# A change to a kernel

A Trainium2 kernel in raw Bass. Each change is traced through the code before it is run; then its result is given, and at the end why.

## The inputs

From the reference program:

~~~python
D_MODEL = 1024
BATCH = 1
SEQ = 2048
DEPTH = 1
DEC_BATCH = 1
DEC_SEQ = 32
PAST_LEN = 1024
CHUNK = 64
D_MIX = D_MODEL
ML_HEADS = 4
ML_DIM = 128
ML_WIDTH = ML_HEADS * ML_DIM
SB_HEADS = 8
SB_DIM = 64
SB_WIDTH = SB_HEADS * SB_DIM
Q_BLOCK = 128
D_FF = 2816
CONV_W = 3
EPS = 1e-6
SPLIT_SIZES = (ML_WIDTH, ML_WIDTH, ML_WIDTH, ML_WIDTH, ML_HEADS, ML_HEADS, SB_WIDTH, SB_WIDTH, SB_WIDTH)
D_IN = 4 * ML_WIDTH + 2 * ML_HEADS + 3 * SB_WIDTH
kernel_name = "hymba_mlstm_stickbreaking_convffn_step"
_drawn_inputs = setup_inputs
def setup_inputs(seed: int = 0) -> dict:
    key = jax.random.key(seed)
    ks = jax.random.split(key, 32)
    nrm = lambda k, shape: jax.random.normal(k, shape, jnp.float32)
    return {
        "x_prompt": nrm(ks[0], (BATCH, SEQ, D_MODEL)),
        "x_sample": nrm(ks[1], (DEC_BATCH, DEC_SEQ, D_MODEL)),
        "c_prompt": nrm(ks[2], (BATCH, D_MODEL)),
        "c_sample": nrm(ks[3], (DEC_BATCH, D_MODEL)),
        "state_mlstm_c": 0.1 * nrm(ks[4], (DEPTH, DEC_BATCH, ML_HEADS, ML_DIM, ML_DIM)),
        "state_mlstm_n": 0.5 * nrm(ks[5], (DEPTH, DEC_BATCH, ML_HEADS, ML_DIM)),
        "state_mlstm_m": 0.5 * nrm(ks[6], (DEPTH, DEC_BATCH, ML_HEADS)),
        "cache_sb_k": nrm(ks[7], (DEPTH, DEC_BATCH, PAST_LEN, SB_HEADS, SB_DIM)),
        "cache_sb_v": nrm(ks[8], (DEPTH, DEC_BATCH, PAST_LEN, SB_HEADS, SB_DIM)),
        "state_ffn_conv": nrm(ks[9], (DEPTH, DEC_BATCH, CONV_W - 1, 2 * D_FF)),
        "w_ada": 0.5 * D_MODEL ** -0.5 * nrm(ks[10], (DEPTH, D_MODEL, 6 * D_MODEL)),
        "b_ada": 0.01 * nrm(ks[11], (DEPTH, 6 * D_MODEL)),
        "norm1_w": 1.0 + 0.02 * nrm(ks[12], (DEPTH, D_MODEL)),
        "w_in": D_MODEL ** -0.5 * nrm(ks[13], (DEPTH, D_MODEL, D_IN)),
        "b_ig": 0.1 * nrm(ks[14], (DEPTH, ML_HEADS)),
        "b_fg": 3.0 + 0.5 * nrm(ks[15], (DEPTH, ML_HEADS)),
        "ml_norm_w": 1.0 + 0.02 * nrm(ks[16], (DEPTH, ML_HEADS, ML_DIM)),
        "sb_q_norm_w": 1.0 + 0.02 * nrm(ks[17], (DEPTH, SB_DIM)),
        "sb_k_norm_w": 1.0 + 0.02 * nrm(ks[18], (DEPTH, SB_DIM)),
        "sb_out_norm_w": 1.0 + 0.02 * nrm(ks[19], (DEPTH, SB_WIDTH)),
        "w_out": D_MIX ** -0.5 * nrm(ks[20], (DEPTH, D_MIX, D_MODEL)),
        "norm2_w": 1.0 + 0.02 * nrm(ks[21], (DEPTH, D_MODEL)),
        "w_up": D_MODEL ** -0.5 * nrm(ks[22], (DEPTH, D_MODEL, 2 * D_FF)),
        "w_conv": CONV_W ** -0.5 * nrm(ks[23], (DEPTH, CONV_W, 2 * D_FF)),
        "b_conv": 0.01 * nrm(ks[24], (DEPTH, 2 * D_FF)),
        "w_down": D_FF ** -0.5 * nrm(ks[25], (DEPTH, D_FF, D_MODEL)),
    }
def setup_inputs(seed=0):
    import zlib
    import numpy as np
    out = dict(_drawn_inputs(seed))
    spreads = {}
    factors = {'cache_sb_k': 4.362,
     'b_fg': 2.693,
     'ml_norm_w': 8.0,
     'sb_q_norm_w': 8.0,
     'sb_k_norm_w': 2.823,
     'sb_out_norm_w': 8.0,
     'norm2_w': 2.784,
     'b_conv': 8.0}
    for name, (base, spread) in spreads.items():
        noise = np.random.default_rng([zlib.crc32(name.encode()), seed]).standard_normal(out[name].shape)
        drawn = base * np.exp(spread * noise) if base else spread * noise
        out[name] = __import__('jax').numpy.asarray(drawn.astype(out[name].dtype))
    for name, factor in factors.items():
        out[name] = (out[name] * factor).astype(out[name].dtype)
    return out
~~~

## The kernel

This version passes the check below. Parts that the changes do not touch are left out, as marked.

~~~python
from contextlib import ExitStack
import numpy as np
import concourse.bass as bass
from concourse import mybir
F32 = mybir.dt.float32
F32R = mybir.dt.float32r
ACT = mybir.ActivationFunctionType
ALU = mybir.AluOpType
AX = mybir.AxisListType
P = 128
D = 1024
KD = D // P
# ... lines 13 to 17 left out
SH, SD = 8, 64
W5 = 512
FF = 2816
NF = FF // P
# ... lines 22 to 54 left out
def sbuf(nc, ctx, name, shape, dt=F32):
    return ctx.enter_context(nc.sbuf_tensor(name, shape, dt))
def psum(nc, ctx, name, shape):
    return ctx.enter_context(nc.psum_tensor(name, shape, F32))
class Turn:
    def __init__(self, t, j, q):
        self.t, self.j, self.q, self.u = t, j, q, j % 2
    def ahead(self, n):
# ... lines 63 to 73 left out
def front(k, c, gc, dec):
# ... lines 75 to 80 left out
    NR, NW, NS, NB, NX = 2, 12, 3, 4, 3
# ... lines 82 to 90 left out
    x_in = [k.sem(f"x_loaded{n}") for n in range(NX)]
# ... lines 92 to 94 left out
    w_high, w_low, w_used, summed, taken = k.sems("w_high", "w_low", "w_used", "projected", "psum_taken")
# ... lines 96 to 110 left out
    with ExitStack() as s:
        with ExitStack() as early:
            h_plain = [sbuf(nc, early, f"h1_plain{n}", [P, KD, TOK]) for n in range(2)]
            xs = sbuf(nc, early, "px", [P, NX + 1, D])
# ... lines 115 to 122 left out
        nw = sbuf(nc, s, "pnw", [P, 2, SD])
        st = sbuf(nc, s, "pst", [P, NX, 3])
# ... lines 125 to 138 left out
        acc = psum(nc, s, "pacc", [P, NB, W5])
        R = psum(nc, s, "pR", [P, 4, W5])
# ... lines 141 to 143 left out
        x = lambda t: xs[:, t % NX]
        junk = xs[:, NX]
# ... lines 146 to 155 left out
        end_a, end_b, end_m, before = (row[0:1, 0:HN].rearrange("o (h n) -> o h n", n=NT) for row in (FG, AB, LF, W1))
# ... lines 157 to 166 left out
        def _(sp):
            def load_x(t):
                at_least(sp, x_turned, t - NX + 1)
                sp.dma_start(x(t), d["x_all"][tok(t), :]).then_inc(x_in[t % NX], 16)
            def load_w(q):
                g, kk = divmod(q, KD)
                at_least(sp, w_low, q - NR + 1)
# ... lines 174 to 182 left out
            for t in range(NX):
# ... lines 184 to 191 left out
            for t in range(NT):
                if t + NX < NT:
                    load_x(t + NX)
# ... lines 195 to 211 left out
        def _(act):
            copy = lambda to, at: nc.scalar.activation(to, at, ACT.Copy)
            def spread(t):
                act.wait_ge(x_in[t % NX], 16 * (t // NX) + 16)
                at_least(act, x_scaled, t - NX + 1)
                nc.scalar.activation(junk, x(t), ACT.Square, accum_out=st[:, t % NX, 0:1]).then_inc(squared, 1)
                act.wait_ge(squared, t + 1)
                nc.scalar.activation(st[:, t % NX, 1:2], st[:, t % NX, 0:1], ACT.Sqrt, bias=c["eps"][:],
                                     scale=1.0 / D).then_inc(std1_ready, 1)
            def split(q):
# ... lines 222 to 230 left out
                copy(weight(q, 0), raw[:, q % NR]).then_inc(w_high, 1)
# ... lines 232 to 249 left out
            def std(m):
                act.wait_ge(reduced, m + 1)
                nc.scalar.activation(nst[:, m % 2, 1], nst[:, m % 2, 0], ACT.Sqrt, bias=c["eps"][:],
                                     scale=1.0 / SD).then_inc(std_ready, 1)
# ... lines 254 to 280 left out
            for t in range(NX):
# ... lines 282 to 287 left out
            spread(NX)
# ... lines 289 to 318 left out
        def _(dve):
            v = nc.vector
            def scale_rows(t):
                dve.wait_ge(std1_ready, t + 1)
                v.reciprocal(st[:, t % NX, 2:3], st[:, t % NX, 1:2]).then_inc(rstd1_ready, 1)
                dve.wait_ge(rstd1_ready, t + 1)
                v.tensor_scalar(x(t), x(t), st[:, t % NX, 2:3], None, ALU.mult).then_inc(x_scaled, 1)
# ... lines 326 to 385 left out
            def norm(m):
                n = FIRST + m
                part = stage[:, n % NS]
                heads = part.rearrange("p (h e) -> p h e", e=SD)
# ... lines 390 to 392 left out
                v.tensor_reduce(nst[:, m % 2, 0], sq[:, m % 2].rearrange("p (h e) -> p h e", e=SD), AX.X,
# ... lines 394 to 397 left out
                v.tensor_tensor(heads, heads, nst[:, m % 2, 2].unsqueeze(2).to_broadcast([P, SH, SD]),
# ... lines 399 to 401 left out
                v.tensor_tensor(heads, heads, nw[:, g:g + 1, :].to_broadcast([P, SH, SD]), ALU.mult).then_inc(weighted, 1)
            dve.wait_ge(sig_ready, 1)
            v.tensor_tensor(c["silu_c"][:], cT[:], sg[:], ALU.mult).then_inc(silu_ready, 1)
            for t in range(NX):
# ... lines 406 to 427 left out
            for n, (a, w) in enumerate(spans):
# ... lines 429 to 437 left out
            v.tensor_scalar(nw[:, 0], nw[:, 0], SD ** -0.5, None, ALU.mult).then_inc(q_scaled, 1)
# ... lines 439 to 446 left out
        def _(pool):
            g_ = nc.gpsimd
            def split_low(q):
                pool.wait_ge(w_high, q + 1)
                g_.tensor_tensor(weight(q, 1), raw[:, q % NR], weight(q, 0).bitcast(F32), ALU.subtract).then_inc(w_low, 1)
# ... lines 452 to 454 left out
            def store_gates():
                for n, (a, w) in enumerate(spans):
# ... lines 457 to 531 left out
        def _(pe):
# ... lines 533 to 552 left out
            def project(n):
# ... lines 554 to 557 left out
                for kk in range(KD):
                    q = g * KD + kk
                    if t == 0:
                        pe.wait_ge(w_low, q + 1)
                    for part, (h, w) in enumerate(((hH, 0), (hL, 0), (hH, 1))):
# ... lines 563 to 567 left out
            def gates():
# ... lines 569 to 571 left out
                for n, (a, w) in enumerate(spans):
                    at_least(pe, gates_taken, n - 3)
                    for kk in range(KD):
                        for part, (wt, h) in enumerate(((wgH, hH), (wgH, hL), (wgL, hH))):
# ... lines 576 to 585 left out
            def turn_weights():
                pe.wait_ge(w_ready, 3)
                for q, row in enumerate((W0, W1, W2)):
# ... lines 589 to 592 left out
            def turn(m):
# ... lines 594 to 602 left out
            modulate()
            for t in range(NT):
                project(t)
                if t + 2 < NT:
                    turn_x(t + 2)
            gates()
            for g in range(1, NG):
                for t in range(NT):
                    project(g * NT + t)
                    m = g * NT + t - FIRST
                    if 0 <= m - 2 < NN * NT:
                        turn(m - 2)
                    if (g, t) == (2, 7):
                        turn_ends()
                    if (g, t) == (2, 10):
                        turn_before()
                    if (g, t) == (3, 1):
                        turn_weights()
def attention(k, c):
    nc, d = k.nc, k.d
    W4, NPB1 = 4, NPB + 1
    PROMPT, SAMPLE, KEYS, QUERIES = range(4)
    heads = [[(PROMPT, h, i, g) for i in range(NPT) for g in reversed(range(i // W4 + 1))] for h in range(SH)]
    PER = len(heads[0])
    aside = [(QUERIES, 0, 0, 0)] + [(KEYS, b, 0, 0) for b in range(NPB1)]
    for n, item in enumerate(aside):
        heads[1].insert(5 * n + 2, item)
    heads[3] = [(SAMPLE, half, NPB, g) for half in range(2) for g in reversed(range(NPB // W4 + 1))] + heads[3]
    items = [item for head in heads for item in head]
    N = len(items)
    scored = [n for n in range(N) if items[n][0] in (PROMPT, SAMPLE)]
    rank = {n: m for m, n in enumerate(scored)}
    M = len(scored)
    tops = [m for m in range(M) if items[scored[m]][3] == items[scored[m]][2] // W4]
    row_of = [sum(t <= m for t in tops) - 1 for m in range(M)]
# ... lines 638 to 644 stand in the diff
    (edge_set, nought_set, z_ready, pass_ready, stop_ready, left_ready, w_ready, turned, av_done, o_taken, past_k_in, past_v_in,
     sample_set, sample_stored) = k.sems(
        "edge_set", "nought_set", "z_ready", "pass_ready", "stop_ready", "left_ready", "weight_ready", "weight_turned",
        "av_done", "o_taken", "past_k_loaded", "past_v_loaded", "sample_tiles_set", "sample_stored")
    taken = [k.sem("turned_taken_by_act"), k.sem("turned_taken_by_dve")]
    stored = [k.sem(f"o_stored{n}") for n in range(RO)]
    with ExitStack() as s:
        Q = sbuf(nc, s, "aq", [P, 2, 2, SEQ], F32R)
        K = sbuf(nc, s, "ak", [P, 2, SEQ], F32R)
        V = sbuf(nc, s, "av", [P, 2, NPT, SD])
        B = sbuf(nc, s, "aB", [P, RB, W5])
        S = sbuf(nc, s, "aS", [P, RS, W5])
        C = sbuf(nc, s, "aC", [P, RC, SEQ + 1])
        A = sbuf(nc, s, "aA", [P, RA, W5])
        of = sbuf(nc, s, "aof", [P, RO, SD])
        xq = sbuf(nc, s, "bxq", [P, W5])
        xk = sbuf(nc, s, "bxk", [P, NPB1, W5])
        qs = sbuf(nc, s, "bq", [P, SH // 2, P])
        ks = sbuf(nc, s, "bk", [P, SH // 2, NPB1 * P])
        vs = sbuf(nc, s, "bv", [P, NPB1, W5])
        far_s = sbuf(nc, s, "bfar", [P, 4, DEC], F32R)
        ofs = sbuf(nc, s, "bof", [P, 2, 4 * SD])
# ... lines 667 to 673 stand in the diff
            kind, a, i, g = items[n]
            return range(W4 * g, min(W4 * g + W4, i + 1))
        def width(n):
            return len(blocks(n)) * P
        def row(n):
            return row_of[rank[n]]
        def top(n):
            return rank[n] in tops
        def last(n):
            return rank[n] in last_of
        def prompt_row(n):
            kind, h, i, g = items[n]
            return h * NPT + i
        def part(ring, depth, n):
            return ring[:, rank[n] % depth, 0:width(n)]
        def left(n):
            kind, a, i, g = items[n]
            at = SEQ - (i + 1) * P + W4 * g * P
            return C[:, row(n) % RC], at, at + width(n)
        def scores(op, n):
            if n in rank:
                op(n, rank[n])
        def every(op, n):
            if 0 <= n < N:
                op(n)
        steps = range(-4, N + 7)
        @block.sync
        def _(sp):
            def load_part(h, at, sem):
                b = h % 2
                for dst, which, flip in ((K[:, b], 1, 0), (Q[:, b, 0], 0, 0), (Q[:, b, 1], 0, 1)):
                    for half in range(2):
                        sp.dma_start(dst[half * SD:(half + 1) * SD, at].bitcast(F32), d["qk_T"][which, half ^ flip, h, :, at]
                                     ).then_inc(sem, 16)
            def load(h):
# ... lines 709 to 719 left out
            def load_values(h):
                b = h % 2
                sp.dma_start(V[:, b], d["proj_out"][3, 0:SEQ, h * SD:(h + 1) * SD]
# ... lines 723 to 731 left out
            def store(n):
# ... lines 733 to 735 left out
                if kind == PROMPT:
                    p = prompt_row(n) % RO
                    sp.dma_start(d["o_d"][tok(i), h * SD:(h + 1) * SD], of[:, p]).then_inc(stored[p], 16)
                else:
                    for j in range(4):
                        at = (4 * h + j) * SD
                        sp.dma_start(d["o_d"][SEQ:SEQ + DEC, at:at + SD],
                                     ofs[j * DEC:(j + 1) * DEC, h, j * SD:(j + 1) * SD]).then_inc(sample_stored, 16)
# ... lines 744 to 752 left out
            for n in range(RO):
                sp.wait_ge(stored[n], 16 * SH * NPT // RO)
            sp.wait_ge(sample_stored, 16 * 9)
        def take(eng, copy, n):
            eng.wait_ge(turned, n + 1)
            kind, a, i, g = items[n]
            if kind == KEYS:
                op = copy(ks[:, :, a * P:(a + 1) * P], X[:, n % NX].rearrange("p (j t) -> p j t", t=P))
            elif kind == QUERIES:
                eng.wait_ge(sample_set, 3)
                for e in range(2):
                    rows = slice(e * SD, (e + 1) * SD)
                    for j in range(2):
                        at = j * (P + 2 * DEC) + e * DEC
                        op = copy(qs[rows].rearrange("p (g j) t -> p g (j t)", g=2)[:, :, at:at + DEC],
                                  X[rows, n % NX].rearrange("p (g j t) -> p g j t", g=2, j=2)[:, :, j, 0:DEC])
            else:
                at_least(eng, av_done, rank[n] - RA + 1)
                op = copy(part(A, RA, n), X[:, n % NX, 0:width(n)])
            op.then_inc(taken[n % 2], 1)
        @block.scalar
        def _(act):
            def passing(n, m):
                act.wait_ge(z_ready, m + 1)
                at_least(act, left_ready, m - RB + 1)
                nc.scalar.activation(part(B, RB, n), part(Z, NZ, n), ACT.Sigmoid, scale=-1.0).then_inc(pass_ready, 1)
            def stopping(n, m):
                if m >= RS:
                    act.wait_ge(turned, scored[m - RS] + 1)
                nc.scalar.activation(part(S, RS, n), part(Z, NZ, n), ACT.Sigmoid).then_inc(stop_ready, 1)
# ... lines 783 to 785 left out
            for n in steps:
                scores(passing, n + 2)
                scores(stopping, n + 2)
                every(take_even, n - 4)
        @block.vector
        def _(dve):
            v = nc.vector
            def passed(n, m):
# ... lines 794 to 796 left out
                if row(n) >= RC:
                    dve.wait_ge(w_ready, last_of[row(n) - RC] + 1)
                v.tensor_tensor_scan(buf[:, a:b][:, ::-1], part(B, RB, n)[:, ::-1], nought[:, 0:width(n)],
# ... lines 800 to 803 left out
            def out(n, m):
# ... lines 805 to 808 left out
                if kind == PROMPT:
                    p = prompt_row(n)
                    at_least(dve, stored[p % RO], 16 * (p // RO))
                    v.tensor_copy(of[:, p % RO], O[:, row(n) % 2, 0:SD]).then_inc(o_taken, 1)
                else:
                    v.tensor_copy(ofs[:, h], O[:, row(n) % 2, 0:4 * SD]).then_inc(o_taken, 1)
# ... lines 815 to 817 left out
            for n in steps:
                scores(passed, n)
                every(take_odd, n - 4)
                scores(out, n - 7)
        @block.gpsimd
        def _(pool):
# ... lines 824 to 828 left out
            for m, n in enumerate(scored):
# ... lines 830 to 832 left out
                at = part(S, RS, n)
                nc.gpsimd.tensor_tensor(at, at, buf[:, a + 1:b + 1], ALU.mult).then_inc(w_ready, 1)
        @block.tensor
        def _(pe):
            def z(n, m):
                kind, h, i, g = items[n]
                to = part(Z, NZ, n)
                span = slice(g * W5, g * W5 + width(n))
                if kind == PROMPT:
# ... lines 842 to 846 left out
                    at_least(pe, stop_ready, m - NZ + 1)
# ... lines 848 to 850 left out
                else:
                    for u in range(2):
                        pe.wait_ge(taken[u], max(x for x in range(N) if items[x][0] in (KEYS, QUERIES) and x % 2 == u) // 2 + 1)
                    at_least(pe, stop_ready, m - NZ + 1)
                    for j in range(2):
                        mm = nc.tensor.matmul(to, qs[:, 2 * h + j], ks[:, 2 * h + j, span], start=(j == 0), stop=(j == 1),
                                              skip_group_check=True)
                if top(n):
                    far = c["far_r"][:] if kind == PROMPT else far_s[:].rearrange("p j t -> p (j t)")
                    mm = nc.tensor.matmul(to[:, width(n) - P:], far, c["ident_r"][:], start=False, stop=True,
                                          skip_group_check=True)
                mm.then_inc(z_ready, 1)
            def turn(n):
                kind, a, i, g = items[n]
                if kind in (KEYS, QUERIES):
                    pe.wait_ge(past_k_in, 48)
                    src, parts = (xk[:, a] if kind == KEYS else xq), 4
                else:
                    pe.wait_ge(w_ready, rank[n] + 1)
                    src, parts = part(S, RS, n), len(blocks(n))
                if n >= NX:
                    pe.wait_ge(taken[n % 2], n // 2)
                for j in range(parts):
                    mm = nc.tensor.transpose(X[:, n % NX, j * P:(j + 1) * P], src[:, j * P:(j + 1) * P], c["ident"][:])
                mm.then_inc(turned, 1)
            def av(n, m):
                kind, h, i, g = items[n]
                r = row(n)
                pe.wait_ge(taken[n % 2], n // 2 + 1)
                if top(n):
                    at_least(pe, o_taken, r - 1)
                    if kind == SAMPLE:
                        pe.wait_ge(past_v_in, 32)
                    elif i == 0:
                        pe.wait_ge(v_in[h % 2], 16 * (h // 2 + 1))
                weight = part(A, RA, n)
                for j, b in enumerate(blocks(n)):
                    value = V[:, h % 2, b] if kind == PROMPT else vs[:, b, h * 4 * SD:(h + 1) * 4 * SD]
                    mm = nc.tensor.matmul(O[:, r % 2, 0:SD if kind == PROMPT else 4 * SD], weight[:, j * P:(j + 1) * P], value,
# ... lines 890 to 899 stand in the diff
    qkv_in = [k.sem("qkv_loaded0"), k.sem("qkv_loaded1")]
    ug_in = [k.sem("ug_loaded0"), k.sem("ug_loaded1")]
    stored = [k.sem("h_stored0"), k.sem("h_stored1")]
    (ones_ready, state_in, k_scaled, q_weighted, v_ready, vw_ready, turned, q_taken, k_taken, qw_taken, d_ready, s_ready,
     dm_ready, w_ready, sw_ready, num_ready, u_ready, decayed, c_ready, dn_ready, ab_ready, fl_ready, rd_ready, h_ready,
     c_stored) = k.sems(
        "ones_ready", "state_loaded", "k_scaled", "q_weighted", "v_ready", "v_weighted", "qk_turned", "q_taken", "k_taken",
        "qw_taken", "exponent_ready", "scores_ready", "exponent_masked", "weights_ready", "scores_weighted",
        "numerator_ready", "update_ready", "memory_decayed", "memory_ready", "den_ready", "den_abs", "den_floored",
        "den_inverse", "h_ready", "memory_stored")
    w_in = [k.sem("w_ada_loaded0"), k.sem("w_ada_loaded1")]
    w_out_in = k.sem("w_out_loaded")
    bias_in, mod_psum, mod_ready, mod_turned, mod_row, mod_stored, plus_one, scale_ready = k.sems(
        "bias_loaded", "mod_summed", "mod_ready", "mod_turned", "mod_row_ready", "mod_stored", "scale_plus_one", "scale_ready")
    NM = 6 * KD - NMOD
    with ExitStack() as s:
        wa = sbuf(nc, s, "mwa", [P, 2, KD, 2 * P])
        mod_rows = sbuf(nc, s, "mmod_rows", [2, NM * P])
        bias = sbuf(nc, s, "mbias", [2, NM * P])
        pm = psum(nc, s, "mpm", [P, W5])
        x = sbuf(nc, s, "mx", [P, 2, 3, MH, MD])
        LG = sbuf(nc, s, "mLG", [2, 2, MH, P])
        RU = sbuf(nc, s, "mRU", [2, 2, MH, P])
        ks = sbuf(nc, s, "mks", [P, 2, MH, MD])
        qw = sbuf(nc, s, "mqw", [P, 2, MH, MD])
        VI = sbuf(nc, s, "mVI", [P, 2, MH, MA])
        VU = sbuf(nc, s, "mVU", [P, 2, MH, MA])
        T = sbuf(nc, s, "mT", [P, 2, 3, MH, P])
        DM = sbuf(nc, s, "mDM", [P, MH, P])
        WX = sbuf(nc, s, "mWX", [P, MH, P])
        SW = sbuf(nc, s, "mSW", [P, 2, MH, P])
        C = [sbuf(nc, s, "mC0", [P, MH, MA]), sbuf(nc, s, "mC1", [P, MH, MA])]
        dn = sbuf(nc, s, "mdn", [P, 4, MH])
        H = sbuf(nc, s, "mH", [P, 2, MH, MD])
        pT = psum(nc, s, "mpT", [P, 3, W5])
        pD = psum(nc, s, "mpD", [P, W5])
        pS = psum(nc, s, "mpS", [P, W5])
        pN = psum(nc, s, "mpN", [P, 2, W5])
# ... lines 938 to 1085 left out
        def _(pe):
            t_ = nc.tensor
            def turn(chunk):
# ... lines 1089 to 1099 left out
                for n, src in enumerate((x[:, u, 0], qw[:, u], ks[:, u])):
# ... lines 1101 to 1111 left out
            def scores(chunk):
                t, u, r = chunk
                pe.wait_ge(q_taken, t + 1)
                pe.wait_ge(k_taken, t + 1)
                at_least(pe, sw_ready, t)
                for h in range(MH):
                    mm = t_.matmul(pS[:, h * P:(h + 1) * P], T[:, u, 2, h], T[:, u, 0, h], start=(h == 0), stop=True,
                                   skip_group_check=True)
                mm.then_inc(s_ready, 1)
# ... lines 1121 to 1149 left out
            def slot(chunk, nxt):
                turn(nxt)
                numerator(chunk)
                scores(nxt)
                update(chunk)
                modulate(chunk)
            chunks(pe, lambda i: (turn(i), scores(i)), slot, lambda i: (numerator(i), update(i)))
# ... lines 1157 to 1161 left out
def output_projection(k, c, raw):
# ... lines 1163 to 1166 left out
    w_low = [k.sem("w_low_even"), k.sem("w_low_odd")]
# ... lines 1168 to 1171 left out
    (w_high, rows_in, summed, std_ready, rstd_ready, normed, weighted, y_ready, turned,
     y_high, y_low, mix_ready, gated, x1_ready) = k.sems(
        "w_high", "rows_loaded", "squares_summed", "std_ready", "rstd_ready",
        "normed", "weighted", "y_ready", "y_turned", "y_high", "y_low", "mix_ready", "gated", "x1_ready")
    with ExitStack() as s:
# ... lines 1177 to 1191 left out
        pT = psum(nc, s, "epT", [P, D])
        xT = psum(nc, s, "exT", [P, D])
        acc = psum(nc, s, "eacc", [P, 2, D])
# ... lines 1195 to 1202 left out
        def weights_split(eng, kk):
            eng.wait_ge(w_high, kk + 1)
            (nc.gpsimd if kk % 2 == 0 else nc.vector).tensor_tensor(
                wL[:, kk], raw[:, kk], wH[:, kk].bitcast(F32), ALU.subtract).then_inc(w_low[kk % 2], 1)
        @block.sync
        def _(sp):
# ... lines 1209 to 1220 left out
            def slot(i):
                residual(i)
                if i.within(3):
                    load(i.ahead(3))
# ... lines 1225 to 1228 left out
        def _(pool):
            for kk in range(0, KD, 2):
                weights_split(pool, kk)
            def store(i):
                pool.wait_ge(x1_ready, i.t + 1)
                pool.dma_start(d["x1_d"][tok(i.t), :], mix[:, i.u]).then_inc(stored[i.u], 16)
                if not first(i):
                    store_h2(i.ahead(-1))
# ... lines 1237 to 1246 left out
        def _(act):
            for kk in range(KD):
                nc.scalar.activation(wH[:, kk], raw[:, kk], ACT.Copy).then_inc(w_high, 1)
# ... lines 1250 to 1282 left out
            def slot(i):
                if i.within(2):
                    high(i.ahead(2))
                squares(i)
                if i.within(3):
                    spread(i.ahead(3))
                scale_rows(i)
                if not first(i):
                    shift(i.ahead(-1))
# ... lines 1292 to 1298 left out
        def _(dve):
# ... lines 1300 to 1330 left out
            def slot(i):
                if i.within(2):
                    norm(i.ahead(2))
                finish(i)
                if i.within(2):
                    low(i.ahead(2))
                invert(i)
                if not first(i):
                    shift(i.ahead(-1))
# ... lines 1340 to 1355 left out
        def _(pe):
            def turn(i):
# ... lines 1358 to 1363 left out
            def slot(i):
                pe.wait_ge(y_low, i.t + 1)
                at_least(pe, gated, i.t - 1)
                for half in range(2):
                    cols = slice(half * W5, (half + 1) * W5)
                    for kk in range(KD):
                        if isinstance(i.t, int) and i.t == 0 and half == 0:
                            pe.wait_ge(w_low[kk % 2], kk // 2 + 1)
                        for n, (a, w) in enumerate(((yH, wH), (yL, wH), (yH, wL))):
# ... lines 1373 to 1375 left out
                if i.within(2):
                    turn(i.ahead(2))
                if not first(i):
                    turn_x1(i.ahead(-1))
# ... lines 1380 to 1386 left out
            turn(Turn(0, 0, 0))
            turn(Turn(1, 1, 0))
            turns_of_four(pe, slot)
            turn_x1(final)
def ffn(k, c):
    nc, d = k.nc, k.d
    NV = 5
# ... lines 1394 to 1396 left out
    LAST = NF - 1
    Q0 = NV * 2 * LAST
# ... lines 1399 to 1402 left out
    ALL_UP = NV * 2 * NF
    ROWS = (18, 19, *range(12), 20, 21, *range(12, 18))
    NR = 8
# ... lines 1406 to 1408 left out
    TILE = 2 * NF * P
# ... lines 1410 to 1416 left out
    (h_high, h_low, w_high, w_low, up_done, up_taken, consts_in, zeroed, first_tap, second_tap, conv_done, silu_ready, act_ready,
     kept, turned, ends_taken, ends_stored, history_set, stored, early_stored) = k.sems(
        "h2_high", "h2_low", "w_up_high", "w_up_low", "up_done", "up_taken", "constants_loaded", "zeroed", "first_tap",
# ... lines 1420 to 1425 left out
    with ExitStack() as s:
# ... lines 1427 to 1445 left out
            ring5 = sbuf(nc, over, "dring", [P, 5, W5])
        U = sbuf(nc, s, "fU", [P, 2, NU])
        V = sbuf(nc, s, "fV", [P, 2, SEQ + DEC])
        cw = sbuf(nc, s, "fcw", [P, 2 * NF, 3])
        cb = sbuf(nc, s, "fcb", [P, 2 * NF])
        cs = sbuf(nc, s, "fcs", [P, 2 * NF, 2])
        ends = sbuf(nc, s, "fends", [P, 2, 2, 2 * NF])
        ends_t = sbuf(nc, s, "fends_t", [4 * NF, 2, P])
        acc = psum(nc, s, "facc", [P, NV, W5])
        down_acc = psum(nc, s, "dacc", [P, 2, W5])
        block = s.enter_context(nc.Block())
        hH = [h[:, w, 0] for w in range(NV)]
        hL = [h[:, w, 1] for w in range(NV)]
        tile_of = lambda ap: ap.rearrange("p (s n e) -> p s n e", s=2, e=P)
        split_tiles = lambda at, last: [tile_of(at[2][:, 0:TILE]), tile_of(at[4][:, 0:TILE]), tile_of(last[:])]
        acts, acts_plain = split_tiles(freed, third), split_tiles(freed_plain, third_plain)
        ring = [ring5[:, n] for n in range(5)] + [freed_plain[4][:, TILE + n * W5:TILE + (n + 1) * W5] for n in range(2)]
        ring.append(freed_plain[3][:, 12 * W5:13 * W5])
        def row_at(at, kk18, kk):
            if kk < 18:
                pair = at[(0, 1, 3)[kk // 6]][:, kk % 6 * 2 * W5:(kk % 6 + 1) * 2 * W5]
                return pair[:, 0:W5], pair[:, W5:]
            if kk < 20:
                return kk18[:, kk - 18, 0], kk18[:, kk - 18, 1]
            if kk == 20:
                return at[0][:, 12 * W5:], at[1][:, 12 * W5:]
            return at[2][:, TILE:TILE + W5], at[2][:, TILE + W5:]
        def row(kk):
            return row_at(freed, rows18, kk)
        def row_plain(kk):
            return row_at(freed_plain, rows18_plain, kk)[1]
        row_group = lambda kk: 0 if kk in (18, 19) else 1 if kk < 6 else 2 if kk < 12 or kk == 20 else 3 if kk == 21 else 4
        group_size = (2, 6, 7, 1, 6)
        window = lambda w: slice(w * WT, (w + 1) * WT)
        def bank(q, w):
# ... lines 1481 to 1486 stand in the diff
        def cols(n):
            return slice(n // NT * W5, (n // NT + 1) * W5)
        @block.sync
        def _(sp):
            def load(i, first):
                for j in range(2):
                    if not first:
                        sp.wait_ge(w_low, 2 * i + j - 1)
                    sp.dma_start(raw[:, j], d["w_up"].rearrange("(q p) n -> p q n", p=P)
                                 [:, :, bass.ds(j * FF + i * P, P)]).then_inc(raw_in[j], 16)
            def store(i):
                sp.wait_ge(act_ready, i + 1)
                sp.dma_start(d["act_d"][0:NPT, :, bass.ds(i, 1), :].rearrange("t p o e -> p t (o e)"),
                             V[:, 0, 0:SEQ].rearrange("p (t e) -> p t e", e=P)).then_inc(stored, 16)
                sp.dma_start(d["act_d"][NPT, :, bass.ds(i, 1), 0:DEC].rearrange("p o e -> p (o e)"),
                             V[:, 0, SEQ:]).then_inc(stored, 16)
            def store_tiles(a, b, sem):
                sp.dma_start(d["act_d"][a:b, :, LAST, :].rearrange("t p e -> p t e"),
                             V[:, 0, a * P:b * P].rearrange("p (t e) -> p t e", e=P)).then_inc(sem, 16)
            def first_rows(kks):
                for kk in kks:
                    sp.dma_start(row_plain(kk), d["w_down"][kk * P:(kk + 1) * P, 0:W5]
                                 ).then_inc(groups_in[row_group(kk)], 16)
            def second_row(kk):
                if kk >= NR:
                    sp.wait_ge(second_low[kk % 2], (kk - NR) // 2 + 1)
                sp.dma_start(ring[kk % NR], d["w_down"][kk * P:(kk + 1) * P, W5:]).then_inc(row_in[kk % NR], 16)
            def load_act(n):
                at, w, t = act_of(n)
                sp.dma_start(acts_plain[n % 3][:, 1, :, 0:w], d["act_d"][t, :, :, 0:w]).then_inc(act_in[n % 3], 16)
            def load_x(n):
                at_least(sp, y_ready, n - 1)
                sp.dma_start(x[:, n % 2], d["x1_d"][tok(n % NT), cols(n)]).then_inc(x_in[n % 2], 16)
            load(0, True)
            for w in range(NV):
                sp.dma_start(hL[w].bitcast(F32), d["h2_d"][:, :, window(w)]).then_inc(h_in[w], 16)
            for t, n in ((cw, "w_conv_T"), (cb, "b_conv_T"), (cs, "conv_state_T")):
                sp.dma_start(t[:], d[n]).then_inc(consts_in, 16)
            with sp.Fori(1, NF) as i:
                load(i, False)
# ... lines 1527 to 1533 stand in the diff
            sp.wait_ge(up_done, Q0 + 6)
            sp.wait_ge(stored, 32 * LAST)
            sp.dma_start(acts_plain[0][:, 1, 0:LAST], d["act_d"][0, :, 0:LAST, :]).then_inc(first_act_in, 16)
            first_rows((21,))
            sp.wait_ge(up_done, Q0 + 8)
            first_rows(range(12, 18))
            sp.wait_ge(act_ready, LAST + 1)
            store_tiles(0, EARLY, early_stored)
            sp.wait_ge(early_stored, 16)
            sp.dma_start(acts_plain[0][:, 1, LAST], d["act_d"][0, :, LAST, :]).then_inc(act_in[0], 16)
            sp.wait_ge(up_done, ALL_UP)
            load_act(1)
            load_x(0)
            for n in range(2):
                src = d["mods"][n:n + 1, (5 * KD - NMOD) * P:(6 * KD - NMOD) * P]
                sp.dma_start(gate[:, n], src.to_broadcast([P, D])).then_inc(gate_in, 16)
            load_x(1)
            sp.wait_ge(act_ready, NF + 1)
            store_tiles(EARLY, NPT, stored)
            sp.dma_start(d["act_d"][NPT, :, LAST, 0:DEC], V[:, 0, SEQ:]).then_inc(stored, 16)
            sp.wait_ge(stored, 32 * NF)
            sp.wait_ge(kept, 2 * NF)
            load_act(2)
            sp.wait_ge(ends_taken, 1)
            for t in range(2):
                sp.dma_start(d["conv_out"][t], ends_t[:, t]).then_inc(ends_stored, 16)
            for n in range(3, ND):
                sp.wait_ge(down_done, n - 2)
                load_act(n)
                load_x(n - 1)
                if n == 4:
                    for kk in range(NR):
                        second_row(kk)
                if n == SWITCH + 1:
                    for kk in range(NR, NF):
# ... lines 1569 to 1572 left out
        def _(act):
            def split(i, j, after):
                act.wait_ge(raw_in[j], 16 * i + 16)
                at_least(act, up_done, after)
                nc.scalar.activation(wH[:, j], raw[:, j], ACT.Copy).then_inc(w_high, 1)
# ... lines 1578 to 1580 left out
            def take_window(q, j, w):
                act.wait_ge(up_done, q + 1)
# ... lines 1583 to 1590 left out
                act.wait_ge(kept, n - 1)
                for w in range(NV):
                    take_window(NV * n + w, j, w)
            def silu(i, at=slice(0, SEQ + DEC)):
                nc.scalar.activation(V[:, 0, at], V[:, 0, at], ACT.Silu).then_inc(silu_ready, 1)
            def first_high(kks):
                for kk in kks:
                    g = row_group(kk)
                    act.wait_ge(groups_in[g], 16 * group_size[g])
                    hi, lo = row(kk)
                    nc.scalar.activation(hi, row_plain(kk), ACT.Copy).then_inc(row_high, 1)
            def high(n, kks=slice(0, NF)):
                at, w, t = act_of(n)
                if kks.stop < NF:
                    act.wait_ge(first_act_in, 16)
                else:
                    act.wait_ge(act_in[n % 3], 16 * (n // 3) + 16)
                nc.scalar.activation(at[:, 0, kks, 0:w], acts_plain[n % 3][:, 1, kks, 0:w], ACT.Copy).then_inc(a_high, 1)
            split(0, 0, 0)
            split(0, 1, 0)
            round_h(0)
            round_h(1)
            for q, (w, j) in enumerate(by_range()):
                take_window(q, j, w)
                if j == 1 and w + 2 < NV:
                    round_h(w + 2)
                if (w, j) == (NV - 1, 0):
                    split(1, 0, 2 * NV - 1)
            act.wait_ge(conv_done, 1)
            silu(0)
            split(1, 1, 2 * NV)
            with act.Fori(1, LAST) as i:
                take(i, 0)
                split(i + 1, 0, NV * (2 * i + 1))
                take(i, 1)
# ... lines 1626 to 1632 stand in the diff
                take_window(Q0 + q, j, w)
                if (w, j) == (1, 1):
                    first_high((18, 19, *range(6)))
                if (w, j) == (2, 1):
                    first_high((*range(6, 12), 20))
                if (w, j) == (3, 0):
                    high(0, slice(0, LAST))
                if (w, j) == (3, 1):
                    first_high((21,))
                    act.wait_ge(conv_done, 2 * LAST + 1)
                    silu(LAST, slice(0, EARLY * P))
                if (w, j) == (4, 0):
                    first_high(range(12, 18))
            high(0, slice(LAST, NF))
            act.wait_ge(conv_done, 2 * LAST + 3)
            silu(LAST, slice(EARLY * P, SEQ + DEC))
            for n in range(1, SWITCH + 1):
                high(n)
            for kk in range(NF):
                act.wait_ge(row_in[kk % NR], 16 * (kk // NR) + 16)
                if kk < LAST:
                    act.wait_ge(w_used, kk + 1)
                else:
                    act.wait_ge(down_done, SWITCH)
                nc.scalar.activation(row(kk)[0], ring[kk % NR], ACT.Copy).then_inc(second_high, 1)
            for n in range(SWITCH + 1, ND):
                high(n)
        @block.gpsimd
        def _(pool):
            def body(i, after):
                for j in range(2):
                    pool.wait_ge(w_high, 2 * i + j + 1)
                    at_least(pool, up_done, after[j])
                    nc.gpsimd.tensor_tensor(wL[:, j], raw[:, j], wH[:, j].bitcast(F32), ALU.subtract).then_inc(w_low, 1)
            def store(n):
# ... lines 1668 to 1672 left out
            with pool.Fori(2, NF) as i:
                body(i, (NV * (2 * i - 1), NV * 2 * i))
            for m, kk in enumerate(ROWS):
# ... lines 1676 to 1680 left out
            for kk in range(0, NF, 2):
# ... lines 1682 to 1689 left out
        def _(dve):
# ... lines 1691 to 1698 left out
            def taps(j, ft, ranges, base):
# ... lines 1700 to 1703 left out
                for m, (at, u0, width) in enumerate(ranges):
# ... lines 1705 to 1708 left out
                for m, (at, u0, width) in enumerate(ranges):
# ... lines 1710 to 1713 left out
            def keep(j, ft):
                for m, rows in enumerate((U[:, j, SEQ:SEQ + 2], U[:, j, NU - 2:NU])):
                    op = v.tensor_copy(ends[:, m, :, ft].rearrange("p r o -> p (r o)"), rows)
                op.then_inc(kept, 1)
            def conv(i, j, first):
                n = 2 * i + j
                ft = bass.ds(i + j * NF, 1)
# ... lines 1721 to 1740 left out
            def low(n, kks=slice(0, NF)):
                at, w, t = act_of(n)
                dve.wait_ge(a_high, n + (kks.stop == NF) + 1)
# ... lines 1744 to 1754 left out
            with dve.Fori(1, LAST) as i:
                body(i, False)
            n = 2 * LAST
            fts = [slice(LAST + j * NF, LAST + j * NF + 1) for j in range(2)]
            for j in range(2):
                history(n + j, j, fts[j])
                dve.wait_ge(up_taken, Q0 + 5 + j)
                dve.wait_ge(act_ready, LAST)
                dve.wait_ge(stored, 32 * LAST)
                taps(j, fts[j], early_part, 2 * n + j)
            low(0, slice(0, LAST))
            dve.wait_ge(silu_ready, NF)
            dve.wait_ge(conv_done, n + 2)
            product(slice(0, EARLY * P))
            for j in range(2):
                dve.wait_ge(up_taken, Q0 + 9 + j)
# ... lines 1771 to 1773 left out
            low(0, slice(LAST, NF))
            dve.wait_ge(silu_ready, NF + 1)
# ... lines 1776 to 1779 left out
            for n in range(ND):
# ... lines 1781 to 1783 left out
                if n == 0:
                    dve.wait_ge(turned, 1)
                    v.tensor_copy(ends_t[:], acc[0:4 * NF, 0, 0:2 * P].rearrange("p (m e) -> p m e", e=P)
                                  ).then_inc(ends_taken, 1)
                if n == SWITCH - 2:
                    for kk in range(1, NF, 2):
# ... lines 1790 to 1795 left out
        def _(pe):
            def up(q, j, w):
                dst = acc[:, bank(q, w), 0:WT]
                for kk in range(KD):
                    for m, (a, b) in enumerate(((wH, hH), (wH, hL), (wL, hH))):
                        mm = nc.tensor.matmul(dst, a[:, j, kk], b[w][:, kk], start=(kk == 0 and m == 0),
                                              stop=(kk == KD - 1 and m == 2))
                mm.then_inc(up_done, 1)
            def body(i):
                for j in range(2):
                    n = 2 * i + j
                    pe.wait_ge(w_high, n + 1)
                    pe.wait_ge(w_low, n + 1)
                    for w in range(NV):
                        pe.wait_ge(up_taken, NV * (n - 1) + w + 1)
                        up(NV * n + w, j, w)
            def down(n):
                at, w, t = act_of(n)
                at_least(pe, gated, n - 1)
                pe.wait_ge(a_low, n + 2 if n else 1)
                for kk in range(NF):
                    if n == 0:
                        pe.wait_ge(row_low, ROWS.index(kk) + 1)
                        if kk == LAST:
                            pe.wait_ge(a_low, 2)
                    if n == SWITCH:
                        pe.wait_ge(second_low[kk % 2], kk // 2 + 1)
                    hi, lo = row(kk)
                    for m, (l, r) in enumerate(((0, hi), (1, hi), (0, lo))):
                        mm = nc.tensor.matmul(down_acc[0:w, n % 2], at[:, l, kk, 0:w], r, start=(kk == 0 and m == 0),
                                              stop=(kk == LAST and m == 2))
                    if n == SWITCH - 1 and kk < LAST:
                        mm.then_inc(w_used, 1)
                mm.then_inc(down_done, 1)
            pe.wait_ge(w_high, 2)
            pe.wait_ge(w_low, 2)
            for q, (w, j) in enumerate(by_range()):
                pe.wait_ge(h_low, w + 1)
                at_least(pe, up_taken, q - NV + 1)
# ... lines 1835 to 1843 stand in the diff
            pe.wait_ge(kept, 2 * NF)
            pe.wait_ge(up_taken, ALL_UP)
            for m in range(2):
                mm = nc.tensor.transpose(acc[0:4 * NF, 0, m * P:(m + 1) * P],
                                         ends[:, m].rearrange("p r n -> p (r n)"), c["ident"][:])
            mm.then_inc(turned, 1)
            for n in range(1, ND):
                down(n)
def build(nc, dram):
    with ExitStack() as ctx:
        k = Kernel(nc, ctx, dram)
        k.scratch("mods", [2, (6 * KD - NMOD) * P])
        k.scratch("qk_T", [2, 2, SH, SD, TOK])
        dram["o_d"] = k.scratch("o_rows", [P + TOK, W5])[P:, :]
        k.scratch("h_d", [TOK, W5])
        k.scratch("ug_d", [2, MH, TOK])
        k.scratch("x1_d", [TOK, D])
        k.scratch("h2_d", [P, KD, TOK])
        k.scratch("act_d", [NT, P, NF, P])
        k.scratch("gates_d", [8, TOK])
        c = {}
        for name, shape, dt in (("ident", [P, P], F32), ("ident_r", [P, P], F32R), ("far_r", [P, P], F32R),
                                ("farc", [P, P], F32), ("nones", [P, P], F32), ("eps", [P, 1], F32), ("mod", [P, 48, 2], F32),
                                ("A1", [P, KD, 2], F32), ("A2", [P, KD, 2], F32), ("silu_c", [P, KD, 2], F32),
                                ("norm2", [P, KD], F32)):
            c[name] = sbuf(nc, ctx, name, shape, dt)
        gc = sbuf(nc, ctx, "gate_cols", [P, NT, 3, MH])
        dec = sbuf(nc, ctx, "decay", [P, NT, MH])
        front(k, c, gc, dec)
        k.end_phase()
        attention(k, c)
        k.end_phase()
        with ExitStack() as s:
            w_out = sbuf(nc, s, "w_out_sb", [P, KD, D])
            mlstm(k, c, gc, dec, w_out)
# ... lines 1879 to 1883 left out
OUTS = {
    "y_out": [TOK, D],
    "conv_out": [2, 4 * NF, P],
# ... lines 1887 to 1890 left out
def layout(i):
# ... lines 1892 to 1902 left out
    return {
# ... lines 1904 to 1916 left out
        "w_conv_T": f(np.asarray(i["w_conv"])[0].reshape(3, 2 * NF, P).transpose(2, 1, 0)),
        "b_conv_T": cols(i["b_conv"], 2 * NF),
        "conv_state_T": f(np.asarray(i["state_ffn_conv"])[0, 0].reshape(2, 2 * NF, P).transpose(2, 1, 0)),
# ... lines 1920 to 1925 left out
        "sb_norms": f(np.broadcast_to(norms, (P, 2, SD))),
    }
def results(r):
    y, pr, cm, m, u = (np.asarray(r[n]) for n in ("y_out", "proj_out", "c_out", "m_out", "conv_out"))
    out = [y[:SEQ].reshape(1, SEQ, D), y[SEQ:SEQ + DEC].reshape(1, DEC, D)]
    for n, rows in enumerate((slice(0, SEQ), slice(SEQ, SEQ + DEC))):
        mem = cm[n].transpose(1, 0, 2)
        out += [mem[None, None, :, :, :MD], mem[None, None, :, :, MD], m[n].reshape(1, 1, MH)]
        out += [pr[g, rows].reshape(1, 1, -1, SH, SD) for g in (6, 3)]
# ... lines 1935 to 1947 left out
~~~

## The check

Each version is built for the chip and then run in the instruction-level simulator with its race detector on. The run must end, and the outputs must be finite and agree with the reference within bounds. A version can fail by a data race, a semaphore race, a deadlock, NaN or inf, wrong values, a read of memory that it has not written, or a refusal by the build. The simulator fills memory that was never written with NaN and refuses most reads of bytes that still belong to an earlier tile. The race detector takes semaphore waits and drains, with what follows from them, as order. Queue order serves between TensorE's matmuls and transposes, except in the row-tile case below; on another engine it does not order a compute instruction's write after an earlier compute instruction's read, whatever the distance. It also counts as data races, when nothing orders them, two engines on one PSUM bank and 32-partition quadrant, reads included; two matmuls from different row tiles of one tiling mode into one bank and quadrant; and two Pool instructions in which different Q7 cores both read or both write the same 16 partitions, the cores being counted from each operand's start partition. A wait on an engine's compute instruction covers its earlier compute instructions. Most reads of SBUF or PSUM bytes last written under another tensor's name are refused, padding included.

## Change 1, to the kernel above

~~~diff
--- before.py
+++ after.py
@@ -638,7 +638,7 @@
     last_of = [t - 1 for t in tops[1:]] + [M - 1]
     NR = len(tops)
     before = lambda h: sum(items[n][0] == SAMPLE or items[n][1] < h for n in scored if items[n][0] != SAMPLE or h > 3)
-    NZ, NX, RB, RS, RA, RC, RO = 3, 2, 4, 8, 4, 4, 8
+    NZ, NX, RB, RS, RA, RC, RO = 4, 2, 4, 8, 4, 4, 8
     qk_in = [k.sem("qk_loaded0"), k.sem("qk_loaded1")]
     first_in = [k.sem(f"first_qk_loaded{n}") for n in range(NPT // 4)]
     v_in = [k.sem("v_loaded0"), k.sem("v_loaded1")]
@@ -667,7 +667,7 @@
         blank = sbuf(nc, s, "bblank", [P, W5])
         Z = psum(nc, s, "a_z", [P, NZ, W5])
         X = psum(nc, s, "a_x", [P, NX, W5])
-        O = psum(nc, s, "a_out", [P, 2, W5])
+        O = psum(nc, s, "a_out", [P, 2, 4 * SD])
         nought = psum(nc, s, "a_0", [P, W5])
         block = s.enter_context(nc.Block())
         def blocks(n):
@@ -890,10 +890,10 @@
                                           start=(top(n) and j == 0), stop=(g == 0 and j == len(blocks(n)) - 1),
                                           skip_group_check=True)
                 mm.then_inc(av_done, 1)
-            for n in steps:
-                every(turn, n - 3)
-                scores(z, n + 4)
-                scores(av, n - 6)
+            for n in steps[::2]:
+                for op, use, ahead in ((turn, every, -3), (z, scores, 4), (av, scores, -6)):
+                    for both in range(2):
+                        use(op, n + ahead + both)
 def mlstm(k, c, gc, dec, w_out):
     nc, d = k.nc, k.d
     MA = MD + 1
@@ -1481,6 +1481,8 @@
             return q % NV if isinstance(q, int) else w
         def by_range():
             return [(w, j) for w in range(NV) for j in range(2)]
+        def last_pair():
+            return [(0, 0), (1, 0), (0, 1), (1, 1)] + by_range()[4:]
         def act_of(n):
             t = n % NT
             return acts[n % 3], DEC if t == NPT else P, t
@@ -1527,7 +1529,7 @@
                 store(i - 1)
             sp.wait_ge(w_low, 2 * NF)
             first_rows((18, 19))
-            sp.wait_ge(up_done, Q0 + 2)
+            sp.wait_ge(up_done, Q0 + 3)
             first_rows(range(6))
             sp.wait_ge(up_done, Q0 + 4)
             first_rows((*range(6, 12), 20))
@@ -1626,7 +1628,7 @@
                 act.wait_ge(conv_done, 2 * i + 1)
                 silu(i)
                 split(i + 1, 1, NV * (2 * i + 2))
-            for q, (w, j) in enumerate(by_range()):
+            for q, (w, j) in enumerate(last_pair()):
                 if w == 0:
                     act.wait_ge(conv_done, 2 * LAST + j - 1)
                     act.wait_ge(kept, 2 * LAST + j - 1)
@@ -1835,9 +1837,9 @@
                 up(q, j, w)
             with pe.Fori(1, LAST) as i:
                 body(i)
-            pe.wait_ge(w_high, 2 * NF)
-            pe.wait_ge(w_low, 2 * NF)
-            for q, (w, j) in enumerate(by_range()):
+            for q, (w, j) in enumerate(last_pair()):
+                pe.wait_ge(w_high, 2 * LAST + j + 1)
+                pe.wait_ge(w_low, 2 * LAST + j + 1)
                 pe.wait_ge(up_taken, Q0 + q - NV + 1)
                 up(Q0 + q, j, w)
             down(0)
~~~

### Trace

1. Hunks in order.
 - Attention constants: `NZ` goes from 3 to 4, so the ring `Z` is four [P, 512] fp32 slots. It is indexed by `rank[n] % NZ`, and `z` waits on `stop_ready` with `m - NZ + 1`.
 - `O` goes from `[P, 2, W5]` to `[P, 2, 4 * SD]`, which is 2 slots of 256 fp32.
 - The PE loop of attention takes two items per trip, in the order turn, turn, z, z, av, av.
 - FFN adds `last_pair()`, an order of (window, half) used by PE and ACT for the last feature tile.
 - The SP wait before `first_rows(range(6))` goes from `Q0 + 2` to `Q0 + 3`.
 - ACT's last loop enumerates `last_pair()`.
 - PE's last loop does the same, and its `w_high`/`w_low` waits become `2 * LAST + j + 1` per pair.

2. PSUM space in attention. Z is 4 × 2 KiB, X is 2 × 2 KiB, O is 2 × 256 × 4 B = 2 KiB, and nought is 2 KiB. The sum is 16 KiB, exactly the 8 banks. Before the change it was 3 + 2 + 2 + 1 = 8 banks. The space fits, and O now holds both of its slots in one bank: slot 0 is bytes 0–1023 and slot 1 is bytes 1024–2047.

3. Widths in O. The prompt matmul writes `0:SD` = 64 columns and the sample matmul writes `0:4 * SD` = 256. Both fit a slot. The copies read `0:SD` and `0:4 * SD`, so no access is out of bounds.

4. Accumulation bits in O. Would `start=` of row r clear the bits of row r-1, now in the same bank? The PE issues the rows in rank order: `start=(top(n) and j == 0)` opens row r only after row r-1's last item, whose `stop` matmul has been issued. Matmuls start and complete in program order, as the Trainium skill's TensorE page states. No earlier group is still open, and a cleared bit leaves the data in place. The values survive.

5. Bank sharing in O between PE and DVE. The deciding wait is in `av`: `at_least(pe, o_taken, r - 1)` when `top(n)`. As in its other uses, a wait for r-1 means rows 0..r-2 have been copied. Row r-1 may still be under copy while row r is written. Formerly slots r % 2 and (r-1) % 2 were different banks, so this was legal. Now both are in one bank on all 128 partitions.

6. First trips, by hand. `items[0]` is (PROMPT, 0, 0, 0), a row of one item: row 0, O slot 0. `items[1]` is (PROMPT, 0, 1, 0), also a top: row 1, slot 1.
 - PE trip n = 6 issues `av(0)` then `av(1)`. For `av(1)`, r = 1, so the `o_taken` threshold is 0 and asks for no copy.
 - The other wait is `taken[1] >= 1`, met by DVE's `take_odd` of item 1.
 - DVE runs `every(take_odd, n - 4)`, so item 1 is taken at DVE step 5.
 - `scores(out, n - 7)` copies row 0 at DVE step 7, later on the same queue.
 The wait that `av(1)` makes therefore covers DVE only up to step 5, not the copy at step 7.

7. Could the unseen lines 805–808 of `out` order the pair the other way? The copy of row 0 must follow `av(0)`. If it waits for `av_done` of that item (1), it is not ordered against `av(1)`. A wait for the next row's `av` would order this pair, but the printed `at_least(pe, o_taken, r - 1)` and the two-slot ring show no such intent. The wait lines are not printed and the diff does not alter them.

8. Could another PE wait order it for later rows? Take item x as a row's last.
 - If x and x+1 share a trip, `av(x+1)` directly follows `av(x)`, and its only waits are `taken` and `o_taken` at r-1. `take` of x+1 is DVE step x+5 or ACT's, while the copy of x is DVE step x+7.
 - If they are in different trips, `turn(x+4)`, `turn(x+5)`, `z(x+11)` and `z(x+12)` stand between. `turn(x+5)` needs `w_ready` of x+5, hence DVE's `passed(x+5)` at step x+5. `z(x+12)` needs `stop_ready` of x+8, and ACT before it waits `left_ready` of x+4.
 None of these reaches DVE step x+7. With all of them prompt items (ranks in step with n), the copy is unordered with row r's matmuls.

9. The rule this meets. The Trainium skill's PSUM page says a TensorE write and a VectorE read on one bank and 32-partition quadrant at once collide even at disjoint columns, and that the guard must go by bank × quadrant. The check counts the same as a data race. The tensor's two column ranges do not help.

10. Does the paired PE loop deadlock earlier? Trip n = x+3 turns x and x+1. `turn(x+1)` needs x-1 taken, and that take needs `av` of x-5; av is done through x-4. `z(x+8)` needs `stop_ready` of x+4 with NZ = 4. ACT gives this at step x+2, needing `left_ready` of x and `turned` of x-4, both available. `av(x-2)` needs its take at DVE step x+2, before which stands `out(x-6)`, whose `av` is done. The range -4..N+6 by twos reaches `av(N-1)`. The loop moves.

11. Z with four slots: `at_least(pe, stop_ready, m - NZ + 1)` frees slot m % 4 after ACT's `stopping`, which follows `passing` on ACT, and a wait on an engine's compute instruction covers its earlier compute instructions. The ring follows NZ everywhere it is printed.

12. FFN. `last_pair` gives q = 0..3 as (0,0), (1,0), (0,1), (1,1). Window 0 is last read at q = 2, so `up_done` Q0+3 frees it, and `first_rows(range(6))` writes `at[0]` only. Row 20 uses `at[0]` and `at[1]` after Q0+4, when both windows are done. `bank(q, w)` uses q % NV on both engines for integer q. DVE's `up_taken` Q0+5 covers (0,0), (1,0), (2,0), and Q0+6 covers half 1 of the same windows. The per-half `w_high`/`w_low` waits cover exactly the half read. `if w == 0` still meets half j's first write of U at (0,j). These hunks hold.

13. Weighing. The one fault found is the pair of O slots in one bank with a wait that still allows row r's matmul beside row r-1's copy. It is open from row 1 and recurs on ordinary prompt rows. No deadlock or value fault was found before it. The forecast is a PSUM bank conflict between TensorE and VectorE, reported as a data race in attention.

Verdict before the run: it fails with a data race (chance of passing: 4 in 100).

### Result

The version failed with a data race.

~~~text
PsumBankConflict: PSUM bank conflict (core 0): DVE READ(a_out) and the earlier PE WRITE(a_out) both use PSUM bank 6, partitions 0-31, and nothing orders them: the earlier instruction is PE instruction #3349 and engine DVE is only synchronized with PE instructions through #3347.
Prior Instruction I-11788 :  PE Matmult out=[dt.float32@a_out_set+256:[[512, 128], [1, 64]]] in=[dt.float32@av_set+64:[[2048, 128], [1, 64]], dt.float32@aA_set+640:[[2048, 128], [1, 128]]] start_tensor_calc=False stop_tensor_calc=True tile_size=(128, 128) tile_position=(0, 0)  update:S[av_done_102]++1
Current Instruction I-8592 : DVE TensorCopy wait:S[av_done_102]>=1 out=[dt.float32@aof_set:[[512, 128], [1, 64]]] in=[dt.float32@a_out_set:[[512, 128], [1, 64]]]  update:S[o_taken_103]++1
~~~

## Trying a fix

Steps 5 and 6 found it: the write at `a_out_set+256`, PE #3349, is `av(1)`'s second matmul; DVE's row-0 copy waits only for `av_done` 1, reaching #3347. Both use bank 6. The `O` line set it off; row r must wait for r copies, preserving the one-bank layout.

~~~diff
--- before.py
+++ after.py
@@ -879,5 +879,5 @@
                 pe.wait_ge(taken[n % 2], n // 2 + 1)
                 if top(n):
-                    at_least(pe, o_taken, r - 1)
+                    at_least(pe, o_taken, r)
                     if kind == SAMPLE:
                         pe.wait_ge(past_v_in, 32)
~~~

Row r's first matmul now follows row r-1's copy, so each pair sharing the bank is ordered. PSUM stays at 8 banks. The risk is a deadlock: `av(n-5)` may wait for `out(n-6)` at DVE step n+1. Before it, `take_odd(n-3)` needs a turn issued earlier in this trip, and `passed(n+1)` needs scores already issued, so the wait can be met. Left-out load and store waits and the FFN reorder remain smaller risks. Chance of passing: 88 in 100.

The patched version passed the check.

The run confirms that row r can wait for all r earlier copies without a deadlock, with `NZ` at 4 and the paired loop kept; the patched version was not run on a chip. The patch cures the fault. It gives up the overlap of row r's matmuls with row r-1's copy. Two whole banks for `O` would allow it, but beside four for `Z` they make 9 of 8. No run tested the FFN hunks alone.

## Why change 1 failed

The rule is in the message and in the Trainium skill's PSUM page: TensorE and VectorE on one bank and quadrant collide even at disjoint columns, with wrong reads. A run on the chip could give wrong values whenever the two overlap in time. In the passing kernel a slot of `O` was a whole bank, so rows r and r-1 never shared one, and a wait for r-1 copies was enough.

The trace in hindsight. The forecast was right, by the true cause: steps 5, 6 and 9 decided it. Step 8's "only waits" leaves out the `past_v_in` wait that `av` makes at the top of a sample row and the `v_in` wait that it makes at the top of a prompt row with `i == 0`; the step's conclusion is limited to prompt items, and the failing `av(1)`, of a prompt item with i = 1, makes neither wait. Step 7 rested on unprinted wait lines; the message settles that doubt, as the copy waits for `av_done` of at least 1 only. The patched version keeps the `NZ` of 4, the paired loop and the FFN hunks, so what steps 10 to 12 conclude of them agrees with its run in the simulator, the first two with the stricter `o_taken` wait in place.

To carry over. When a change narrows the slots of a PSUM ring, recompute which 2 KiB bank each slot falls in, and check that the waits which let one engine write a slot also order it against another engine's access to any slot in the same bank and quadrant.
